# A change to a kernel

A Trainium2 kernel in raw Bass. Each change is traced through the code before it is run; then its result is given, and at the end why.

## The inputs

From the reference program:

~~~python
D_MODEL = 1024
BATCH = 1
SEQ = 256
DEPTH = 2
DEC_BATCH = 8
DEC_SEQ = 4
PAST_LEN = 1024
PAGE_SIZE = 128
N_HEADS = 16
HEAD_DIM = D_MODEL // N_HEADS
KV_HEADS = 4
HEADS_PER_KV = N_HEADS // KV_HEADS
KV_WIDTH = KV_HEADS * HEAD_DIM
ROT_DIM = HEAD_DIM // 4
ROPE_THETA = 500000.0
CMP_BLOCK = 32
SEL_BLOCK = 64
CMP_PER_SEL = SEL_BLOCK // CMP_BLOCK
TOP_N = 8
WINDOW = 512
Q_BLOCK = 64
N_BRANCH = 3
FORCE_BONUS = float(HEADS_PER_KV + 1)
NSA_IN_WIDTH = N_HEADS * HEAD_DIM + 6 * KV_WIDTH + N_BRANCH * N_HEADS
CONV_WIDTH = 3
CONV_DIM = D_MODEL
D_FF = (7 * D_MODEL) // 2
N_EXPERTS = 8
TOP_K = 2
N_ATTN_LAYERS = (DEPTH + 1) // 2
N_CONV_LAYERS = DEPTH // 2
N_DENSE_FFN = (DEPTH + 1) // 2
N_MOE_FFN = DEPTH // 2
EPS = 1e-6
kernel_name = 'nsa_shortconv_moe_hybrid_step'
~~~

The reference program's inputs, by name, type and shape:

~~~text
x_prompt: float32 [1, 256, 1024]
x_sample: float32 [8, 4, 1024]
cache_cmp_kv: float32 [1, 80, 128, 2, 4, 64]
cache_sel_kv: float32 [1, 80, 128, 2, 4, 64]
cache_win_kv: float32 [1, 8, 512, 2, 4, 64]
state_conv: float32 [1, 8, 2, 1024]
page_table: int32 [8, 8]
c_prompt: float32 [1, 1024]
c_sample: float32 [8, 1024]
w_ada: float32 [2, 1024, 6144]
b_ada: float32 [2, 6144]
g_norm_mix: float32 [2, 1024]
g_norm_ffn: float32 [2, 1024]
g_norm_final: float32 [1024]
w_nsa_in: float32 [1, 1024, 2608]
w_nsa_out: float32 [1, 1024, 1024]
w_cmp_k: float32 [1, 32, 64, 64]
pe_cmp_k: float32 [1, 32, 64]
w_cmp_v: float32 [1, 32, 64, 64]
pe_cmp_v: float32 [1, 32, 64]
w_conv_in: float32 [1, 1024, 3072]
w_conv: float32 [1, 3, 1024]
w_conv_out: float32 [1, 1024, 1024]
w_ff_gu: float32 [1, 1024, 7168]
w_ff_down: float32 [1, 3584, 1024]
w_router: float32 [1, 1024, 8]
b_router: float32 [1, 8]
w_moe_gu: float32 [1, 8, 1024, 7168]
w_moe_down: float32 [1, 8, 3584, 1024]
~~~

## The kernel

This version passes the check below. Parts that the changes do not touch are left out, as marked.

~~~python
from contextlib import ExitStack
import concourse.bass as bass
from concourse import mybir
F32 = mybir.dt.float32
F32R = mybir.dt.float32r
I32 = mybir.dt.int32
ALU = mybir.AluOpType
ACT = mybir.ActivationFunctionType
AX = mybir.AxisListType.X
D = 1024
DC = D // 128
SEQ = 256
NB, NT = 8, 4
NTOK = SEQ + NB * NT
HD = 64
FF = 3584
NE = 8
KVW = 256
PROJ = 2560
TAIL = 544
SCALE = HD ** -0.5
BIG = 1.0e30
EPS = 1e-6
RING = 6
SLOT = 2048
SLOTS_E = 128
TILES_E = 42
SPLIT = 3
HALF = SLOT // 2
SPLIT_F = 2
# ... lines 31 to 36 stand in the diff
SPLIT_AT_C = SPLIT_AT_F + TILES_F
TILES_C = 16
SPLIT_AT_M = SPLIT_AT_C + TILES_C
TOK = [(0, 128), (128, 128), (256, 32)]
CONSTS = [("ident", 128), ("causal", 256), ("rot", 128), ("ckcos", 32), ("cksin", 32), ("tcos", 24), ("tsin", 24),
          ("cmpadd", 16), ("cmpmul", 16), ("headsum", 128), ("bonus", 17), ("winmask", 4), ("newmask", 128),
          ("rowtok", 512), ("rowhead", 16), ("before", 289), ("repn", 128), ("vbdmask", 16), ("earlier", 128),
          ("ones", 128), ("iota", 128), ("valid", 3), ("eps", 1)]
AT = {}
_o = 0
for _n, _w in CONSTS:
    AT[_n] = (_o, _w)
    _o += _w
NCONST = _o
class Count:
    def __init__(self, sem):
        self.sem, self.n = sem, 0
    def inc(self, ins):
        ins.then_inc(self.sem, 1)
# ... lines 56 to 58 left out
def trunk(nc, A, O):
    with ExitStack() as ctx:
        def sb(name, shape, dt=F32):
            return ctx.enter_context(nc.sbuf_tensor(name, shape, dt))
        def sem(name):
            return ctx.enter_context(nc.semaphore(name))
        ps = ctx.enter_context(nc.psum_tensor("ps", [128, 8, 512], F32))
# ... lines 66 to 229 left out
        score = smp[:, 68:136].rearrange("p (t j) -> p t j", t=4)
# ... lines 231 to 257 left out
        s_mod_ready = sem("s_mod_ready")
# ... lines 259 to 293 left out
        s_probs_turned = sem("s_probs_turned")
        s_probsT_ready = sem("s_probsT_ready")
        s_pv_done = sem("s_pv_done")
        s_o_taken = sem("s_o_taken")
        s_bank_turned = sem("s_bank_turned")
        s_bank_act = sem("s_bank_act")
        s_bank_dve = sem("s_bank_dve")
        s_cmp_done = sem("s_cmp_done")
        s_sraw_ready = sem("s_sraw_ready")
        s_craw_ready = sem("s_craw_ready")
        s_srot_done = sem("s_srot_done")
        s_pcmp_done = sem("s_pcmp_done")
        s_crow_ready = sem("s_crow_ready")
        s_crow_turned = sem("s_crow_turned")
        s_key0_turned = sem("s_key0_turned")
        s_key0_taken = sem("s_key0_taken")
        s_rot_done = sem("s_rot_done")
        s_ck_ready = sem("s_ck_ready")
        s_seq_scores = sem("s_seq_scores")
# ... lines 313 to 318 stand in the diff
        s_group_pv = sem("s_group_pv")
        s_group_o = sem("s_group_o")
        s_wo_done = sem("s_wo_done")
        s_h_split = sem("s_h_split")
        s_ffn_silu = sem("s_ffn_silu")
        s_ffn_taken = sem("s_ffn_taken")
        s_ffn_act = sem("s_ffn_act")
        s_conv_copied = sem("s_conv_copied")
        s_state_taken = sem("s_state_taken")
        s_u_ready = sem("s_u_ready")
        s_tail_ready = sem("s_tail_ready")
        s_z_ready = sem("s_z_ready")
        s_state_in = sem("s_state_in")
        s_state_turned = sem("s_state_turned")
        s_tail_turned = sem("s_tail_turned")
        s_tail_rows = sem("s_tail_rows")
        s_kv_stored = sem("s_kv_stored")
        s_lgT_done = sem("s_lgT_done")
        s_lgT_taken = sem("s_lgT_taken")
# ... lines 338 to 377 left out
        s_modrow = sem("s_modrow")
# ... lines 379 to 388 left out
        def ada_tile():
            i = len(ada_at)
            ada_at.append(len(stream))
            w = A["w_ada"][i // 24][256 * (i % 4):256 * (i % 4) + 256, 1024 * (i // 4 % 6):1024 * (i // 4 % 6) + 1024]
            stream.append([(0, 128, w.rearrange("(k p) n -> p k n", p=128), 2)])
        for what in FIRST:
            if what == "a":
                ada_tile()
            else:
                c = len(cmp_at)
                cmp_at.append(len(stream))
                stream.append(("page", "cmp", c % 8, c // 8))
        T_GATES = len(stream)
        stream.append([(0, 128, quarter(A["w_nsa_in"][0], 0, 2560, 8, 48), 8)])
        nsa_at = []
        for i in range(2 * TILES_N):
            if i % 2 == 0:
                nsa_at.append(len(stream))
                stream.append([(0, 128, quarter(A["w_nsa_in"][0], 512 * (i // 2 % 2), 512 * (i // 4), 4, 512), 4)])
            if i in ADA_IN_N:
                ada_tile()
# ... lines 410 to 415 stand in the diff
            stream.append(("win", tau, kv))
        T_WO = len(stream)
        for ch in range(2):
            for gp in range(2):
                w = A["w_nsa_out"][0].rearrange("(g r d) n -> g d r n", g=4, r=4)
# ... lines 421 to 427 stand in the diff
            if i < 28:
                w, r0, c0 = A["w_ff_gu"][0], 512 * (i % 2), FF * (i // 2 % 2) + 512 * (i // 4)
            else:
                w, r0, c0 = A["w_ff_down"][0], 512 * ((i - 28) % 7), 512 * ((i - 28) // 7)
            stream.append([(0, 128, quarter(w, r0, c0, 4, 512), 4)])
        T_CI = len(stream)
        for jt in range(2):
            for wh in range(3):
                pair(A["w_conv_in"][0], wh * 1024 + jt * 512)
        T_CO = len(stream)
        for h in range(2):
            for ch in range(2):
                stream.append([(0, 128, quarter(A["w_conv_out"][0], 512 * h, ch * 512, 4, 512), 4)])
        T_MOE = len(stream)
        def by_pool(ent):
            return isinstance(ent, tuple) and ent[:2] == ("page", "sel") and ent[2] % 2 == 1 and ent[3] == 1
        total = [0] * RING
        need = []
        for n, ent in enumerate(stream):
# ... lines 447 to 454 left out
        for n in range(T_MOE):
            if n in ada_at:
                freed.append((s_ada_done, ada_at.index(n) + 1))
# ... lines 458 to 461 left out
                n_read += 1
                freed.append((s_pe_read, n_read))
        def wait_tile(pe, n):
            if need[n] is None:
                pe.wait_ge(s_values_in[stream[n][2] // 2], 128)
            else:
                pe.wait_ge(s_slot[n % RING], need[n])
        def wait_expert_tile(eng, e, i):
            q = (T_MOE + i) % RING
            eng.wait_ge(s_slot[q], e * (16 * TILES_E // RING) + (total[q] + 16 * (i // RING + 1)))
        def slot(n, kc=4):
            w = {2: 1024, 4: 512, 8: 48}[kc]
            return ring[:, n % RING, 0:kc * w].rearrange("p (k n) -> p k n", k=kc)
        def dst_n(ap):
            n = 1
            for d_ in ap.shape[1:]:
                n *= d_
            return n
        def turned(j, dst):
# ... lines 481 to 493 stand in the diff
        def j_keys(tau):
            return J_SEL + 16 * (tau - 1)
        def j_probs(tau):
            return J_SEL + 12 * min(tau + 1, 3) + 4 * tau
        def pages(n):
            return ring[:, n % RING, :].rearrange("p (k n) -> p k n", k=8)
        block = ctx.enter_context(nc.Block())
        @block.sync
        def _(sp):
            sp.dma_start(pgt[:], A["page_table"].rearrange("(o b) p -> o (b p)", o=1)).then_inc(s_pages_in, 16)
            page = {}
            for n, ent in enumerate(stream):
                if n == cmp_at[0]:
                    sp.wait_ge(s_pages_in, 16)
                if isinstance(ent, tuple) and ent[0] == "page":
                    _, kind, b, kv = ent
                    src = A["cache_cmp_kv"] if kind == "cmp" else A["cache_sel_kv"]
                    if kind == "cmp" or kv == 0:
                        page[b] = [sp.value_load(pgt[0:1, b * 8 + j:b * 8 + j + 1], min_val=0, max_val=src.shape[1] - 1)
# ... lines 513 to 517 left out
                if isinstance(ent, tuple) and ent[0] == "page":
                    for j in range(8):
                        sp.dma_start(pages(n)[:, j, :], src[0, bass.ds(page[b][j], 1), :, kv].rearrange("o r g d -> (o r) (g d)")
                                     ).then_inc(s_slot[n % RING], 16)
                    continue
                if isinstance(ent, tuple):
                    _, tau, kv = ent
                    for b2 in range(2):
                        sp.dma_start(pages(n)[:, 4 * b2:4 * b2 + 4, :],
                                     A["cache_win_kv"][0, 2 * tau + b2, :, kv].rearrange("(j p) g d -> p j (g d)", p=128)
# ... lines 528 to 554 left out
        def _(g):
            g.wait_ge(s_wbd_clear, 1)
            for kv, nm_ in enumerate(("w_cmp_k", "w_cmp_v")):
                for g2 in range(2):
                    g.dma_start(wbd[64 * g2:64 * g2 + 64, kv, :, 64 * g2:64 * g2 + 64],
# ... lines 560 to 604 left out
        def _(a):
# ... lines 606 to 613 left out
            for kv, nm_ in enumerate(("pe_cmp_k", "pe_cmp_v")):
                for g2 in range(2):
                    a.dma_start(rowsP[:, kv * 128 + g2 * 64:kv * 128 + g2 * 64 + 64], A[nm_][0]).then_inc(s_rows_in, 16)
# ... lines 617 to 622 left out
            def mod_rows(s):
                a.wait_ge(s_ada_done, 4 * (s + 1))
                if s:
                    a.wait_ge(s_mod_turned, s)
                a.activation(modrow[:].rearrange("p (h n) -> p h n", h=2), mod_out(s), ACT.Copy).then_inc(s_modrow, 1)
# ... lines 628 to 649 left out
            def scale_shift(n):
                lay, v = n // 2, 3 * (n % 2)
                a.wait_ge(s_mod_ready, 6 * lay + v + 2)
# ... lines 653 to 663 left out
            for c in range(16):
# ... lines 665 to 670 left out
                if c in (4, 9):
                    mod_rows(c // 5)
# ... lines 673 to 692 left out
            for t, (_, m) in enumerate(TOK):
# ... lines 694 to 696 left out
            for ct in range(4):
                for i in range(4 * ct + 2, 4 * ct + 6):
                    proj_hi(i)
                    if i in (8, 12, 16):
                        mod_rows(i // 4)
# ... lines 702 to 730 left out
            a.activation(ScP, ScP, ACT.Exp, scale=SCALE).then_inc(s_cscore_exp, 1)
            for g in range(3):
                take_key0(g)
            a.wait_ge(s_sc_shift, 1)
            a.activation(PcG, PcG, ACT.Exp, scale=SCALE).then_inc(s_sc_exp, 1)
            for g in range(3, 12):
                take_key0(g)
            for i in range(34):
                if i < 32:
                    w = 128 * (2 - i // 16)
                    a.wait_ge(s_negmax_ready, i + 1)
                    for k in range(2):
                        a.activation(Ssb[:, i % 3, k * w:k * w + w], Ssb[:, i % 3, k * w:k * w + w], ACT.Exp,
                                     bias=small[:, 8 * (i % 3) + 2 + k:8 * (i % 3) + 3 + k], scale=SCALE,
                                     accum_out=small[:, 8 * (i % 3) + 4 + k:8 * (i % 3) + 5 + k]).then_inc(s_exp_ready, 1)
                if i >= 2:
                    u = i - 2
                    w = 128 * (2 - u // 16)
                    a.wait_ge(s_probs_turned, u + 1)
# ... lines 750 to 755 stand in the diff
                a.wait_ge(s_snegmax, tau + 1)
                for k, (lo, hi) in enumerate(((0, 1056), (1056, 1600))):
                    a.activation(SS[:, lo:hi], SS[:, lo:hi], ACT.Exp, bias=small[:, 38 + k:39 + k], scale=SCALE,
                                 accum_out=small[:, 40 + k:41 + k]).then_inc(s_sexp_ready, 1)
            exps(0)
            take_keys(1)
            for tau in range(4):
                if tau:
                    a.wait_ge(s_group_pv, tau)
                take(j_probs(tau), PT[:, 0:4, :])
                take(j_probs(tau) + 2, PT[:, 8:12, :])
                if tau < 3:
                    exps(tau + 1)
                if tau < 2:
                    take_keys(tau + 2)
            a.wait_ge(s_group_pv, 4)
            squares(1, range(3))
            ffn_hi(0)
            ffn_hi(1)
            squares(1, range(3, DC))
            deviation(1)
# ... lines 777 to 784 stand in the diff
                    j = i // 4
                    a.wait_ge(s_tile_done, 2 * (SPLIT_AT_F + 4 * j + 2))
                    if j >= 2:
                        a.wait_ge(s_ffn_act, j - 1)
                    else:
                        a.wait_ge(s_h_split, 8)
                    a.activation(sgF[:, j % 2], ps[:, 0:4, 0:NTOK], ACT.Silu).then_inc(s_ffn_silu, 1)
            conv_hi(0)
            squares(2, range(4, DC))
            a.dma_start(strow, A["state_conv"][0].rearrange("b j d -> (b j) d")).then_inc(s_state_in, 16)
            deviation(2)
            conv_hi(1)
            scale_shift(2)
            for i in range(2, TILES_C):
                conv_hi(i)
                k = (i - 3) // 2
                if i % 2 == 1 and k in (0, 1, 3, 4):
                    wh, jt = k % 3, k // 3
                    a.wait_ge(s_tile_done, 2 * (SPLIT_AT_C + 2 * k + 2))
                    b0 = 4 * (k % 2)
# ... lines 805 to 876 left out
        def _(v):
            ch = Count(s_dve_chain)
            def link(ins):
                ch.inc(ins)
                ch.wait(v)
# ... lines 882 to 897 left out
            def fold(s):
                lay, k = s // 6, s % 6
                v.wait_ge(s_mod_turned, s + 1)
                m = modT[:, lay, k]
                ins = v.tensor_tensor(m.rearrange("p (j h) s -> p j h s", h=2),
                                      mod_in(s).rearrange("p h (j r) -> p j h r", j=4)[:, :, :, 0:9],
                                      b_adaT[:, lay, 8 * k:8 * k + 8].rearrange("p (j h) -> p j h", h=2).unsqueeze(3
                                                                              ).to_broadcast([128, 4, 2, 9]), ALU.add)
                if k in (1, 4):
                    link(ins)
                    g_ = (g_mixT, g_ffnT)[k // 4]
                    ins = v.scalar_tensor_tensor(out=m, in0=m, scalar=1.0, in1=g_[:, lay].unsqueeze(2).to_broadcast([128, 8, 9]),
                                                 op0=ALU.add, op1=ALU.mult)
                ins.then_inc(s_mod_ready, 1)
# ... lines 912 to 918 left out
            def sample_scale_shift(n):
                lay, k = n // 2, 3 * (n % 2)
                v.wait_ge(s_mod_ready, 6 * lay + k + 2)
# ... lines 922 to 926 left out
                for t in range(NT):
                    ins = v.tensor_tensor(hS[:, :, :, t], nS[:, :, :, t], modT[:, lay, k, :, 1:9], ALU.add)
# ... lines 929 to 933 left out
            def norm_split(n, xh, xl, half=None):
                lay, k = n // 2, 3 * (n % 2)
                v.wait_ge(s_mod_ready, 6 * lay + k + 2)
# ... lines 937 to 939 left out
                for c in range(DC + 1):
                    if c < DC:
# ... lines 942 to 946 left out
                        ins = v.tensor_tensor(hS, nS, modT[:, lay, k, c, 1:9].unsqueeze(2).to_broadcast([128, NB, NT]), ALU.add)
# ... lines 948 to 959 left out
            def residual(lay, k, src, cs=range(DC)):
                v.wait_ge(s_mod_ready, 6 * lay + k + 1)
                for c in cs:
                    y = src(c)
                    ys = small[:, 64 + 32 * (c % 2):96 + 32 * (c % 2)]
                    v.scalar_tensor_tensor(out=xT[:, c, 0:SEQ], in0=y[:, 0:SEQ], scalar=modT[:, lay, k, c, 0:1],
                                           in1=xT[:, c, 0:SEQ], op0=ALU.mult, op1=ALU.add)
# ... lines 967 to 969 left out
                    v.tensor_tensor(xT[:, c, SEQ:], xT[:, c, SEQ:], ys, ALU.add).then_inc(s_x_ready, 1)
            def raw_keys(hh):
                kv, half = hh // 2, hh % 2
                raw = (kraw, vraw)[kv]
                v.wait_ge(s_cmp_done, hh + 1)
                if half == 0:
                    link(v.tensor_copy(peb[:, kv:kv + 1], ps[:, 6, 256:257]))
                v.tensor_scalar(raw[:, half], ps[:, 6, 0:256], peb[:, kv:kv + 1], None, ALU.add).then_inc(s_sraw_ready, 1)
            def rope_cmp(dst, raw, rot, g, n, o):
# ... lines 979 to 983 left out
                return v.tensor_tensor(f(dst), f(dst), f(ckt[:, o:o + g * n]), ALU.add)
            normalize(0)
            for c in range(16):
# ... lines 987 to 998 left out
                if c in (6, 11):
                    fold(c // 7)
# ... lines 1001 to 1037 left out
            def rope(grp, upto, ts=range(3)):
                v.wait_ge(s_proj_act, upto)
                v.wait_ge(s_proj_dve, upto)
                for t in ts:
# ... lines 1042 to 1063 left out
                    for x1, x2, tv, co, si in parts:
                        v.tensor_tensor(x1, tv[0], tv[1], ALU.subtract)
                        ins = v.tensor_tensor(x2, tv[2], tv[3], ALU.add)
                    ins.then_inc(s_rope_done, 1)
                    v.wait_ge(s_rope_done, 3 * grp + t + 1)
            for i in range(2, 20):
                proj_lo(i)
                if i in (10, 14, 17):
                    fold(2 + (i - 10) // 3)
# ... lines 1073 to 1079 left out
            for t, (_, m) in enumerate(TOK):
# ... lines 1081 to 1083 left out
            for t, (_, m) in enumerate(TOK):
# ... lines 1085 to 1089 left out
            for i in range(12):
                if i == 8:
                    v.wait_ge(s_crow_turned, 1)
                    v.tensor_scalar(praw[:, 0], ps[:, 7, 0:16], peb[:, 0:1], None, ALU.add)
                    v.tensor_scalar(praw[:, 1], ps[:, 7, 16:32], peb[:, 1:2], None, ALU.add).then_inc(s_craw_ready, 1)
# ... lines 1095 to 1131 left out
            for t in range(2):
                sc = ScP[:, t, :].rearrange("p (c g n) -> p c g n", c=8, g=2)
                for g2 in range(2):
                    ins = v.tensor_tensor(sc[:, :, g2, :],
                                          ps[:, CSBANK[g2], 256 + 64 * t:320 + 64 * t].rearrange("p (c n) -> p c n", c=8),
                                          ca[:, t].unsqueeze(1).to_broadcast([128, 8, 8]), ALU.add)
            link(ins)
            link(v.tensor_reduce(mxc, s32, AX, ALU.max))
# ... lines 1140 to 1144 left out
            for t in range(4):
                ins = v.tensor_reduce(grow[:, t, :], gtmp[:, t].rearrange("p h b -> p b h"), AX, ALU.add)
            link(ins)
            link(v.tensor_reduce(mx4, PcG, AX, ALU.max))
# ... lines 1149 to 1154 left out
            link(v.tensor_reduce(smc, s32, AX, ALU.add))
            link(v.tensor_scalar_max(smc, smc, 1e-30))
            link(v.reciprocal(smc, smc))
            for t in range(2):
                gv = vP[:, t, 512:560].rearrange("p (g k r b) -> p g k r b", g=2, k=2, r=4)
                for gp in range(2):
                    for k in range(2):
                        mv = smc[:, 16 * t:16 * t + 16].rearrange("p (g r k) -> p g r k", g=2, k=2)[:, gp, :, k]
                        ins = v.tensor_tensor(mv, mv, gv[:, gp, k, :, 0], ALU.mult)
            link(ins)
            v.tensor_tensor(s32, s32, smc.unsqueeze(2).to_broadcast([128, 32, 8]), ALU.mult).then_inc(s_cprob_ready, 1)
            v.wait_ge(s_cprob_turned, 1)
            v.tensor_copy(PTc[:], ps[:, 5, 0:256].rearrange("p (t n) -> p t n", t=2)).then_inc(s_cprobT_ready, 1)
            rf = [rank[:, i].rearrange("p t j i -> p (t j) i") for i in range(2)]
            sn = selneg.rearrange("p t j -> p (t j)")
            def select(i):
                if i == 0:
                    v.wait_ge(s_sc_exp, 1)
                    link(v.tensor_reduce(sm4, PcG, AX, ALU.add))
                    link(v.reciprocal(sm4, sm4))
                    v.tensor_tensor(PcG, PcG, sm4.unsqueeze(2).to_broadcast([128, 4, 32]), ALU.mult).then_inc(s_cprobs, 1)
# ... lines 1176 to 1182 stand in the diff
                    si_ = score[:, t].unsqueeze(1).to_broadcast([128, 17, 17])
                    sj_ = score[:, t].unsqueeze(2).to_broadcast([128, 17, 17])
                    v.tensor_tensor(rank[:, 0, t], si_, sj_, ALU.is_gt)
                    link(v.tensor_tensor(rank[:, 1, t], si_, sj_, ALU.is_equal))
                    link(v.tensor_tensor(rank[:, 1, t], rank[:, 1, t], C("before").rearrange("p (j i) -> p j i", j=17), ALU.mult))
                if i == 9:
                    link(v.tensor_tensor(rf[0], rf[0], rf[1], ALU.add))
                if i == 10:
                    link(v.tensor_reduce(sn, rf[0], AX, ALU.add))
                if i == 11:
                    v.tensor_scalar(sn, sn, 7.5, -BIG, ALU.is_gt, ALU.mult)
                    link(v.tensor_tensor(PcG, PcG, grow[:, :, 0].unsqueeze(2).to_broadcast([128, 4, 32]), ALU.mult))
            for i in range(35):
                if i < 32:
                    t = 1 - i // 16
                    w = 128 * (t + 1)
                    Sv = Ssb[:, i % 3, 0:2 * w].rearrange("p (k n) -> p k n", k=2)
                    mx, nm = small[:, 8 * (i % 3):8 * (i % 3) + 2], small[:, 8 * (i % 3) + 2:8 * (i % 3) + 4]
                    v.wait_ge(s_scores_done, i + 1)
                    if i >= 3:
                        v.wait_ge(s_probs_turned, i - 2)
                    v.tensor_tensor(Sv, ps[:, i % 3, 0:2 * w].rearrange("p (k n) -> p k n", k=2),
                                    C("causal")[:, 256 - w:256].unsqueeze(1).to_broadcast([128, 2, w]), ALU.add
                                    ).then_inc(s_scores_taken, 1)
                    v.wait_ge(s_scores_taken, i + 1)
                    link(v.tensor_reduce(mx, Sv, AX, ALU.max))
                    v.tensor_scalar_mul(nm, mx, -SCALE).then_inc(s_negmax_ready, 1)
                if 1 <= i < 33:
                    u = i - 1
                    t, hh = 1 - u // 16, u % 16
                    gp, r, g2 = hh // 8, (hh // 2) % 4, hh % 2
                    w = 128 * (t + 1)
                    Sv = Ssb[:, u % 3, 0:2 * w].rearrange("p (k n) -> p k n", k=2)
                    sm, rg = small[:, 8 * (u % 3) + 4:8 * (u % 3) + 6], small[:, 8 * (u % 3) + 6:8 * (u % 3) + 8]
                    v.wait_ge(s_exp_ready, 2 * (u + 1))
                    link(v.reciprocal(rg, sm))
                    h = gp * 8 + g2 * 4 + r
                    link(v.tensor_tensor(rg, rg, vP[:, t, 512 + 3 * h + 1:512 + 3 * h + 3], ALU.mult))
                    v.tensor_tensor(Sv, Sv, rg.unsqueeze(2).to_broadcast([128, 2, w]), ALU.mult).then_inc(s_probs_ready, 1)
                if i >= 3 and (i - 3) % 2 == 1:
                    u = i - 3
                    t, c = 1 - u // 16, (u % 16) // 2
# ... lines 1225 to 1230 stand in the diff
                v.wait_ge(s_group_scores, tau + 1)
                v.tensor_tensor(SS[:, 0:1024].rearrange("p (j n) -> p j n", j=16),
                                ps[:, 0:2, :].rearrange("p a (j n) -> p (a j) n", n=64),
                                selneg[:, tau, 0:16].unsqueeze(2).to_broadcast([128, 16, 64]), ALU.add)
                v.scalar_tensor_tensor(out=SS[:, 1024:1056], in0=ps[:, 3, 0:32], scalar=selneg[:, tau, 16:17], in1=nm_,
                                       op0=ALU.add, op1=ALU.add)
                v.tensor_copy(SS[:, 1060:1568], ps[:, 2, 4:512])
                v.tensor_tensor(SS[:, 1056:1060], ps[:, 2, 0:4], C("winmask"), ALU.add)
                link(v.tensor_tensor(SS[:, 1568:1600], ps[:, 3, 32:64], nm_, ALU.add))
                v.tensor_reduce(small[:, 36:37], SS[:, 0:1056], AX, ALU.max)
                link(v.tensor_reduce(small[:, 37:38], SS[:, 1056:1600], AX, ALU.max))
                v.tensor_scalar_mul(small[:, 38:40], small[:, 36:38], -SCALE).then_inc(s_snegmax, 1)
            shift(0)
            take_keys(1)
            for tau in range(4):
                SS = SS2[tau % 2]
                v.wait_ge(s_sexp_ready, 2 * (tau + 1))
                link(v.reciprocal(small[:, 42:44], small[:, 40:42]))
                link(v.tensor_tensor(small[:, 42:44], small[:, 42:44], grow[:, tau, 1:3], ALU.mult))
# ... lines 1250 to 1266 left out
                            c0 = 128 + b2 * 64 + gp * 32 + g2 * 16
                            t0 = SEQ + (2 * tau + b2) * NT
                            ins = v.tensor_copy(oT[p_, 4 * gp:4 * gp + 4, t0:t0 + NT],
                                                ps[p_, 7, c0:c0 + 16].rearrange("p (r t) -> p r t", t=NT))
                ins.then_inc(s_group_o, 1)
            def from_wo(c):
                v.wait_ge(s_wo_done, c + 1)
                return ps[:, c % 6, :]
            v.wait_ge(s_group_o, 4)
            def ffn_lo(i):
                v.wait_ge(s_split_hi, 2 * (SPLIT_AT_F + i + 1))
                v.tensor_tensor(flo[:, i % SPLIT_F, :], ring[:, ffn_at[i] % RING, :], fhi[:, i % SPLIT_F, :].bitcast(F32),
                                ALU.subtract).then_inc(s_lo_ready, 2)
            def from_dn(c):
                v.wait_ge(s_tile_done, 2 * (SPLIT_AT_F + 28 + 7 * (c // 4 + 1)))
                return ps[:, c, :]
            residual(0, 2, from_wo, range(3))
            ffn_lo(0)
            ffn_lo(1)
            residual(0, 2, from_wo, range(3, DC))
# ... lines 1287 to 1294 stand in the diff
                    j = (i - 5) // 4
                    sg = sgF[:, j % 2]
                    v.wait_ge(s_ffn_silu, j + 1)
                    v.wait_ge(s_tile_done, 2 * (SPLIT_AT_F + 4 * j + 4))
                    v.tensor_tensor(sg, sg, ps[:, 4:8, 0:NTOK], ALU.mult).then_inc(s_ffn_taken, 1)
                    v.wait_ge(s_ffn_taken, j + 1)
                    link(v.tensor_copy(actFh[:, 4 * j:4 * j + 4, :], sg))
                    v.tensor_tensor(actFl[:, 4 * j:4 * j + 4, :], sg, actFh[:, 4 * j:4 * j + 4, :].bitcast(F32),
                                    ALU.subtract).then_inc(s_ffn_act, 1)
            def conv_lo(i):
                v.wait_ge(s_split_hi, 2 * (SPLIT_AT_C + i + 1))
                v.tensor_tensor(clo[:, i % SPLIT_F, :], ring[:, (T_CI + i) % RING, :], chi[:, i % SPLIT_F, :].bitcast(F32),
                                ALU.subtract).then_inc(s_lo_ready, 2)
            conv_lo(0)
            residual(0, 5, from_dn, range(4, DC))
            norm_split(2, cTh, cTl, lambda: conv_lo(1))
            conv_lo(2)
            link(v.memset(uP[:, :, 0:2], 0.0))
            v.wait_ge(s_state_turned, 1)
# ... lines 1314 to 1324 left out
            def outer(c):
# ... lines 1326 to 1330 left out
                for j in (1, 2):
                    v.scalar_tensor_tensor(out=ct_[:, 0:SEQ], in0=uP[:, c, j:j + SEQ], scalar=w_convT[:, j, c:c + 1],
                                           in1=ct_[:, 0:SEQ], op0=ALU.mult, op1=ALU.add)
                    link(v.scalar_tensor_tensor(out=cS, in0=uS[:, c, :, j:j + NT], scalar=w_convT[:, j, c:c + 1],
                                                in1=cS, op0=ALU.mult, op1=ALU.add))
# ... lines 1336 to 1379 left out
            v.tensor_tensor(lg[:, 0:2, :], ps[:, 7, 288:304].rearrange("p (t e) -> p t e", t=2),
                            br[:].unsqueeze(1).to_broadcast([128, 2, 8]), ALU.add)
            link(v.tensor_tensor(lg[0:32, 2, :], ps[0:32, 7, 304:312], br[0:32, :], ALU.add))
# ... lines 1383 to 1389 left out
            link(v.tensor_tensor(rkA[:], rkA[:], rkB[:], ALU.add))
            link(v.tensor_reduce(selE, rkA[:], AX, ALU.add))
# ... lines 1392 to 1394 left out
            link(v.tensor_reduce(mE[:, 0:3], lg[:], AX, ALU.max))
# ... lines 1396 to 1404 left out
            link(v.tensor_reduce(mE[:, 4:7], cw, AX, ALU.add))
# ... lines 1406 to 1410 left out
            link(v.tensor_reduce(mE[:, 12:13], ps[:, 7, 344:352], AX, ALU.max))
# ... lines 1412 to 1434 left out
            def add_share(g, c):
                v.wait_ge(s_share_done, g * 8 + (c + 1))
                v.tensor_tensor(yacc[:, c, :], yacc[:, c, :], ps[:, 6 if c < 4 else 6 + c % 2, 0:NTOK], ALU.add
# ... lines 1438 to 1442 left out
            def experts(rnd):
# ... lines 1444 to 1459 left out
                with v.Fori(0, NE) as e0:
                    e = e0 + NE * rnd
                    for i in range(TILES_E):
# ... lines 1463 to 1475 left out
                        if i == 19:
                            v.wait_ge(s_weights_turned, e + 1)
                            v.tensor_scalar(DT[:], ps[:, 7, 0:NTOK], 0.0, None, ALU.is_gt)
                            v.tensor_reduce(slotw, ps[:, 7, 0:NTOK], AX, ALU.add).then_inc(s_scatter_ready, 1)
# ... lines 1480 to 1518 left out
        def _(pe):
# ... lines 1520 to 1538 left out
            pe.wait_ge(s_x_ready, 8)
            def norm(n, cs=range(DC)):
                for c in cs:
                    if n and c == 0:
                        pe.wait_ge(s_std_ready, n)
                    pe.wait_ge(s_sq_ready, 8 * n + c + 1)
                    ins = mm(ps[:, SSBANK[n], 0:NTOK], C("ones"), nT[:, c, :], c, DC)
                    if c == 7:
                        ins.then_inc(s_ss_done, 1)
            def h_ready(n):
                pe.wait_ge(s_h_prompt, 8 * (n + 1))
                pe.wait_ge(s_h_sample, n + 1)
            def turn_mod(s):
                pe.wait_ge(s_modrow, s + 1)
                if s:
                    pe.wait_ge(s_mod_ready, s)
                for h in range(2):
                    ins = pe.transpose(mod_in(s)[:, h, :], modrow[:, 128 * h:128 * h + 128], ident)
                ins.then_inc(s_mod_turned, 1)
# ... lines 1558 to 1565 stand in the diff
                        for j in range(4):
                            c0 = 256 * j + n * h
                            out = (mod_out(s)[:, h, :] if pieces == 2 else ps[:, MOD_BANK[s], 0:256])[32 * j:32 * j + 32]
                            ins = mm(out, csP[:, kc, :], slot(ada_at[i], 2)[:, kk, c0:c0 + n], kc, 8)
                ins.then_inc(s_ada_done, 1)
            jb = [0]
            def bank_free():
                j = jb[0]
                jb[0] += 1
                back = 4 if j < J_SEL else 3
                if j >= J_SEL + 3 or 4 <= j < J_SEL:
                    q = j - back
                    pe.wait_ge(s_bank_act if q % 2 == 0 else s_bank_dve, q // 2 + 1)
                return TURN_BANK[j % 4] if j < J_SEL else 4 + (j - J_SEL) % 3
            def copied():
                pe.wait_ge(s_bank_act, (jb[0] + 1) // 2)
                pe.wait_ge(s_bank_dve, jb[0] // 2)
            def turn_cache(t):
                n = cmp_at[t]
# ... lines 1585 to 1596 left out
            for hh in range(4):
                kv, half = hh // 2, hh % 2
                for what in FIRST[7 * hh:7 * hh + 7] if hh < 2 else FIRST[14:20] if hh == 2 else FIRST[20:]:
                    if what == "a":
                        ada_step(na)
                        na += 1
                    else:
                        turn_cache(nc_)
                        if nc_ in (5, 10):
                            turn_mod(nc_ // 6)
# ... lines 1607 to 1621 left out
                for l in range(32):
                    ins = mm(ps[:, 6, 0:nblk], wbd[:, kv, l, :], Tmain[:, l, 0:nblk], l, 32)
# ... lines 1624 to 1633 left out
            pe.wait_ge(s_mod_ready, 2)
            pe.wait_ge(s_proj_split, 2)
            pe.wait_ge(s_ck_ready, 1)
            def project(ct):
# ... lines 1638 to 1642 left out
                for kc in range(8):
# ... lines 1644 to 1652 left out
                    if kc % 2 == 1:
                        ins.then_inc(s_tile_done, 1)
                        if i in (7, 11, 15):
                            turn_mod(2 + (i - 7) // 4)
                        if i in ADA_IN_N:
                            ada_step(8 + ADA_IN_N.index(i))
# ... lines 1659 to 1664 left out
            pe.wait_ge(s_mod_ready, 5)
# ... lines 1666 to 1673 left out
            for kv in range(2):
                src = Ttail[:, kv, :].rearrange("p (n l) -> p n l", l=32)
                for l in range(32):
                    ins = mm(ps[0:16, 6, 128 * kv:128 * kv + 128], src[:, :, l], wbd[:, kv, l, :], l, 32)
# ... lines 1678 to 1757 left out
            for i in range(35):
# ... lines 1759 to 1776 left out
                    ins.then_inc(s_probs_turned, 1)
                if i == 3:
                    pe.wait_ge(s_cprobs, 1)
                    mm(ps[:, 7, 0:128], C("headsum"), PcG.rearrange("p t n -> p (t n)"), 0, 1).then_inc(s_importance, 1)
                if i >= 3:
                    u = i - 3
                    t, hh = 1 - u // 16, u % 16
                    c, g2 = hh // 2, hh % 2
                    bank = 5 + (u // 2) % 2
                    pe.wait_ge(s_probsT_ready, u + 1)
                    if g2 == 0:
                        if u >= 4:
                            pe.wait_ge(s_o_taken, u // 2 - 1)
                        pe.matmul(ps[:, bank, 0:128], Vbd[:, c, :], PTc[:, t, :], start=True, stop=False,
                                  skip_group_check=True)
                    g_ = 2 * (c // 4) + g2
                    for k in range(2):
                        for kt in range(t + 1):
                            c0 = 256 * k + 64 * g_
                            ins = pe.matmul(ps[64 * g2:64 * g2 + 64, bank, 0:128], vP[:, kt, c0:c0 + 64],
# ... lines 1797 to 1802 stand in the diff
                pe.transpose(ps[:, 7, 128:256], osb, ident).then_inc(s_osb_turned, 1)
            def scores(tau):
                if tau:
                    copied()
                    pe.wait_ge(s_snegmax, tau)
                for part in range(5):
                    for b2 in range(2):
                        b = 2 * tau + b2
                        for gp in range(2):
                            o_ = slice(32 * (2 * b2 + gp), 32 * (2 * b2 + gp) + 32)
                            q_ = qbd[:, b, 32 * gp:32 * gp + 32]
                            if part == 0:
                                ins = mm(ps[o_, 0, :], q_, TS[:, tau % 2, b2, gp, 0:512], 0, 1)
                            elif part == 1:
                                ins = mm(ps[o_, 1, :], q_, TS[:, tau % 2, b2, gp, 512:1024], 0, 1)
                            elif part == 2:
                                ins = mm(ps[o_, 2, :], q_, TW[:, tau % 2, b2, gp, :], 0, 1)
                            elif part == 3:
                                ins = mm(ps[o_, 3, 0:32], q_, kTn[:, gp, 0, :], 0, 1)
# ... lines 1822 to 1884 left out
            def wo_bank(ch):
                def f(b):
                    c = 4 * ch + b
                    if c >= 6:
                        pe.wait_ge(s_x_ready, 8 + c - 5)
                    return ps[:, c % 6, 0:NTOK]
                return f
            for ch in range(2):
                dense(T_WO + 2 * ch, lambda kc: oT[:, kc, :], wo_bank(ch), s_wo_done)
            norm(1, (6, 7))
            def split_mm(out, hi, lo, xh, xl, first, last):
                pe.matmul(out, hi, xh, start=first, stop=False)
                pe.matmul(out, hi, xl, start=False, stop=False)
                return pe.matmul(out, lo, xh, start=False, stop=last)
            def w_block(hi, lo, i, k, b):
                c0 = 512 * k + 128 * b
                return hi[:, i % SPLIT_F, c0:c0 + 128], lo[:, i % SPLIT_F, c0:c0 + 128]
            for i in range(28):
                j, u, half = i // 4, (i // 2) % 2, i % 2
# ... lines 1904 to 1913 stand in the diff
                        pe.wait_ge(s_h_split, kc + 1)
                    for b in range(4):
                        ins = split_mm(ps[:, 4 * u + b, 0:NTOK], *w_block(fhi, flo, i, k, b), hTh[:, kc, :], hTl[:, kc, :],
# ... lines 1917 to 1933 stand in the diff
                for i in range(7):
                    t = 28 + 7 * ch + i
                    if t == 40:
                        norm(2, range(4))
                    pe.wait_ge(s_lo_ready, 2 * (SPLIT_AT_F + t + 1))
                    if ch == 0:
                        pe.wait_ge(s_ffn_act, i + 1)
                    for kc in range(4):
                        m = 4 * i + kc
                        for b in range(4):
                            ins = split_mm(ps[:, 4 * ch + b, 0:NTOK], *w_block(fhi, flo, t, kc, b), actFh[:, m, :], actFl[:, m, :],
                                           m == 0, m == 27)
                    ins.then_inc(s_tile_done, 2)
            norm(2, range(4, DC))
            pe.wait_ge(s_std_ready, 3)
            for i in range(12):
                k, half = i // 2, i % 2
                if i == 2:
                    pe.wait_ge(s_state_in, 16)
# ... lines 1953 to 2026 left out
            def gather(g):
                pe.wait_ge(s_picked, g + 1)
                for h in range(2):
                    for t, (_, m) in enumerate(TOK):
# ... lines 2031 to 2128 left out
def constants():
# ... lines 2130 to 2165 left out
    for tau in range(4):
# ... lines 2167 to 2182 left out
    return np.concatenate([t[n] for n, _ in CONSTS], 1)
# ... lines 2184 to 2203 left out
~~~

## The check

Each version is built for the chip and then run in the instruction-level simulator with its race detector on. The run must end, and the outputs must be finite and agree with the reference within bounds. A version can fail by a data race, a semaphore race, a deadlock, NaN or inf, wrong values, a read of memory that it has not written, or a refusal by the build. The simulator fills memory that was never written with NaN and refuses most reads of bytes that still belong to an earlier tile.

## Change 1, to the kernel above

~~~diff
--- before.py
+++ after.py
@@ -31,6 +31,7 @@
 TURN_BANK = [3, 4, 5, 7]
 FIRST = ["a", "c", "a", "c", "a", "c", "c"] * 2 + ["a", "c", "a", "c", "c", "c"] + ["c"] * 4
 ADA_IN_N = range(2, 14)
+ADA_IN_P = [5, 6, 7, 8, 14, 15, 16, 17, 23, 24, 25, 26]
 TILES_F = 42
 TILES_N = 10
 SPLIT_AT_F = TILES_N
@@ -313,6 +314,7 @@
         s_group_scores = sem("s_group_scores")
         s_cprobs = sem("s_cprobs")
         s_importance = sem("s_importance")
+        s_importance_taken = sem("s_importance_taken")
         s_snegmax = sem("s_snegmax")
         s_sexp_ready = sem("s_sexp_ready")
         s_group_probs = sem("s_group_probs")
@@ -410,6 +412,9 @@
         T_SEL = len(stream)
         tile_k, tile_v = {}, {}
         for kv, tau in ((0, 0), (0, 1), (1, 0), (0, 2), (1, 1), (0, 3), (1, 2), (1, 3)):
+            if (kv, tau) == (0, 1):
+                for _ in ADA_IN_P:
+                    ada_tile()
             (tile_k, tile_v)[kv][tau] = len(stream)
             for b in (2 * tau, 2 * tau + 1):
                 stream.append(("page", "sel", b, kv))
@@ -421,7 +426,7 @@
                 stream.append([(64 * g2, 64, w[2 * gp + g2][:, :, ch * 512:ch * 512 + 512], 4) for g2 in range(2)])
         T_FU = len(stream)
         for i in range(TILES_F):
-            if 2 <= i < 28 and i % 4 in (2, 3):
+            if 2 <= i < 16 and i % 4 in (2, 3):
                 ada_tile()
                 ada_tile()
             ffn_at.append(len(stream))
@@ -481,13 +486,13 @@
             np_, n = dst.shape[0], dst_n(dst)
             src = ps[0:np_, TURN_BANK[j % 4] if j < 64 else 4 + (j - 64) % 3, 0:n]
             return src if len(dst.shape) == 2 else src.rearrange("p (k n) -> p k n", n=dst.shape[2])
-        MOD_BANK = [0, 1, 6, 7, 6]
+        MOD_BANK = [0, 1, 6, 7, 6, 7, 7, 7]
         def mod_out(s):
-            if s < 5:
+            if s < 8:
                 return ps[:, MOD_BANK[s], 0:256].rearrange("p (h n) -> p h n", h=2)
             return ps[:, 4:6, 288:416]
         def mod_in(s):
-            if s < 5:
+            if s < 8:
                 return ps[:, MOD_BANK[s], 256:512].rearrange("p (h n) -> p h n", h=2)
             return ps[:, 0:2, 288:416]
         J_SEL = 64
@@ -750,6 +755,8 @@
                     if u >= 2:
                         a.wait_ge(s_pv_done, u - 1)
                     a.activation(PTs[:, u % 2, 0:2 * w], ps[:, 3 + u % 2, 0:2 * w], ACT.Copy).then_inc(s_probsT_ready, 1)
+                if i in (10, 19, 28):
+                    mod_rows(5 + i // 10)
             a.wait_ge(s_pv_done, 32)
             def exps(tau):
                 SS = SS2[tau % 2]
@@ -777,8 +784,8 @@
             scale_shift(1)
             for i in range(2, TILES_F):
                 ffn_hi(i)
-                if i < 28 and i % 4 == 2:
-                    mod_rows(5 + i // 4)
+                if i < 16 and i % 4 == 2:
+                    mod_rows(8 + i // 4)
                 if i == 39:
                     squares(2, range(4))
                 if i < 28 and i % 4 == 3:
@@ -1176,7 +1183,9 @@
                 if i == 4:
                     v.wait_ge(s_importance, 1)
                     link(v.memset(score[:, :, 16:17], 0.0))
-                    link(v.tensor_reduce(score[:, :, 0:16], ps[:, 7, 0:128].rearrange("p (t n c) -> p t n c", t=4, c=2), AX, ALU.add))
+                    v.tensor_reduce(score[:, :, 0:16], ps[:, 7, 0:128].rearrange("p (t n c) -> p t n c", t=4, c=2), AX, ALU.add
+                                    ).then_inc(s_importance_taken, 1)
+                    v.wait_ge(s_importance_taken, 1)
                     link(v.tensor_tensor(score, score, C("bonus").unsqueeze(1).to_broadcast([128, 4, 17]), ALU.add))
                 if 5 <= i < 9:
                     t = i - 5
@@ -1225,6 +1234,8 @@
                     v.wait_ge(s_pv_done, u + 1)
                     v.tensor_copy(oT[:, c, 128 * t:128 * t + 128], ps[:, 5 + (u // 2) % 2, 0:128]).then_inc(s_o_taken, 1)
                 select(i)
+                if i in (12, 21, 30):
+                    fold(4 + i // 10)
             def shift(tau):
                 SS = SS2[tau % 2]
                 nm_ = C("newmask").rearrange("p (t n) -> p t n", t=4)[:, tau]
@@ -1287,8 +1298,8 @@
             norm_split(1, hTh, hTl)
             for i in range(2, TILES_F):
                 ffn_lo(i)
-                if i < 32 and i % 4 == 0:
-                    fold(4 + i // 4)
+                if i < 20 and i % 4 == 0:
+                    fold(7 + i // 4)
                 if i == 38:
                     residual(0, 5, from_dn, range(4))
                 if i % 4 == 1 and 5 <= i <= 29:
@@ -1558,8 +1569,10 @@
             def ada_step(i, pieces=1):
                 s, n = i // 4, 256 // pieces
                 wait_tile(pe, ada_at[i])
-                if i % 4 == 0 and s == 4:
-                    pe.wait_ge(s_mod_ready, 3)
+                if i % 4 == 0 and s in (4, 6, 7):
+                    pe.wait_ge(s_mod_ready, 3 if s == 4 else s)
+                if i == 20:
+                    pe.wait_ge(s_importance_taken, 1)
                 for kk in range(2):
                     kc = 2 * (i % 4) + kk
                     for h in range(pieces):
@@ -1797,6 +1810,10 @@
                                             PTs[:, u % 2, (k * (t + 1) + kt) * 128:(k * (t + 1) + kt) * 128 + 128],
                                             start=False, stop=(k == 1 and kt == t), skip_group_check=True)
                     ins.then_inc(s_pv_done, 1)
+                if i in ADA_IN_P:
+                    ada_step(20 + ADA_IN_P.index(i))
+                if i in (11, 20, 29):
+                    turn_mod(4 + i // 10)
             pe.wait_ge(s_o_taken, 16)
             def turn_out(tau):
                 pe.wait_ge(s_osb_ready, tau + 1)
@@ -1904,10 +1921,10 @@
                 pe.wait_ge(s_lo_ready, 2 * (SPLIT_AT_F + i + 1))
                 if j and half == 0:
                     pe.wait_ge(s_ffn_taken if u else s_ffn_silu, j)
-                if i % 4 == 2:
-                    pe.wait_ge(s_modrow, 6 + j)
+                if i % 4 == 2 and j < 4:
+                    pe.wait_ge(s_modrow, 9 + j)
                 if j and i % 4 == 0:
-                    pe.wait_ge(s_mod_ready, 5 + j)
+                    pe.wait_ge(s_mod_ready, min(8 + j, 12))
                 for k in range(4):
                     kc = 4 * half + k
                     if i < 2:
@@ -1917,17 +1934,17 @@
                                        kc == 0, kc == 7)
                     if k == 3:
                         ins.then_inc(s_tile_done, 2)
-                    if (i % 4, k) == (0, 3):
+                    if (i % 4, k) == (0, 3) and j < 4:
                         if j:
                             pe.wait_ge(s_ffn_taken, j)
-                        ada_step(20 + 4 * j, 2)
-                        ada_step(21 + 4 * j, 2)
-                    if (i % 4, k) == (1, 1):
-                        ada_step(22 + 4 * j, 2)
-                        ada_step(23 + 4 * j, 2)
-                    if (i % 4, k) == (3, 1):
+                        ada_step(32 + 4 * j, 2)
+                        ada_step(33 + 4 * j, 2)
+                    if (i % 4, k) == (1, 1) and j < 4:
+                        ada_step(34 + 4 * j, 2)
+                        ada_step(35 + 4 * j, 2)
+                    if (i % 4, k) == (3, 1) and j < 4:
                         pe.wait_ge(s_ffn_silu, j + 1)
-                        turn_mod(5 + j)
+                        turn_mod(8 + j)
             for ch in range(2):
                 pe.wait_ge(s_ffn_taken if ch else s_ffn_silu, 7)
                 pe.wait_ge(s_mod_ready, 12)
~~~

### Trace

1. The hunks, in order.
 - `ADA_IN_P` is a new list of 12 loop indices.
 - `s_importance_taken` is a new semaphore.
 - The stream gets 12 ada tiles before the (0, 1) key pages, through `ring`, `ada_at` and `s_slot`.
 - The FFN stream places ada tiles only for i below 16.
 - `MOD_BANK` grows to 8 entries with bank 7 for s = 5, 6, 7; `mod_out` and `mod_in` switch at 8.
 - ScalarE's prompt loop calls `mod_rows(5 + i // 10)` at 10, 19, 28 (`s_ada_done`, `s_mod_turned`, `s_modrow`).
 - ScalarE's FFN calls become `mod_rows(8 + i // 4)` for i below 16.
 - `select(4)` increments and waits `s_importance_taken` in place of a link.
 - VectorE's prompt loop calls `fold(4 + i // 10)` at 12, 21, 30.
 - VectorE's FFN calls become `fold(7 + i // 4)` for i below 20.
 - `ada_step` waits `s_mod_ready` for s in (4, 6, 7), and `s_importance_taken` at i == 20.
 - TensorE's prompt loop calls `ada_step(20 + ...)` and `turn_mod(4 + i // 10)` at 11, 20, 29.
 - TensorE's FFN waits on `s_modrow` and `s_mod_ready` and its `turn_mod` are shifted by three and its ada steps by 12; all are bounded by j < 4 except the `s_mod_ready` wait, which is capped at 12.

2. Tile counts. `FIRST` holds 3 + 3 + 2 = 8 letters "a". `ADA_IN_N` has 12 members, so 20 tiles come before the prompt loop. `ADA_IN_P` adds 12, giving 32. In the FFN, i in 2, 3, 6, 7, 10, 11, 14, 15 adds two each, giving 48. That is 12 values of s times four. The FFN steps run 32 + 4*0 to 35 + 4*3 = 47, so every tile is consumed once. The total matches.

3. Ring order of the 12 new tiles. They stand behind the key pages of tau 0. ScalarE takes all twelve key0 groups before its loop (`for g in range(3, 12): take_key0(g)`), so those pages are meant to be consumed before the loop's ada steps. The slot bookkeeping keys on `n in ada_at` with `s_ada_done` at `ada_at.index(n) + 1`, and steps are issued in index order. The rest of the bookkeeping is left out; nothing printed contradicts it.

4. Bank 7 at the first new step. TensorE at i == 3 writes `ps[:, 7, 0:128]`; VectorE reads it in `select(4)`. Could `ada_step(20)` at i = 5 overwrite it? `if i == 20: pe.wait_ge(s_importance_taken, 1)` holds TensorE until the `tensor_reduce` carrying `.then_inc(s_importance_taken, 1)` completes. VectorE's trip 4 needs `s_scores_done` 5 and `s_pv_done` 2, both from TensorE trips up to 4, so this wait does not cycle. VectorE also waits on the same semaphore before adding the bonus to `score`, which replaces the removed link.

5. Accumulation in bank 7. Each step writes partitions 32j to 32j+31, columns 0:256, with the start flag at kc 0 only, over four steps at i = 5, 6, 7, 8. The Trainium skill says a first matmul clears bits over bank times quadrant, and the four groups lie in four quadrants. In the printed loop, scores use banks 0 to 2, turned probabilities 3 and 4, the products 5 and 6, and bank 7 has only the importance. That closes the first group.

6. The semaphore chain through the loop. Counts on entry: `mod_rows` ran for s = 0, 1 (c // 5 at 4 and 9) and s = 2, 3, 4 (i // 4 at 8, 12, 16). So `s_modrow` is 5. Folds 0 to 4 are due (c // 7 at 6 and 11 gives 0 and 1; 2 + (i - 10) // 3 at 10, 14, 17 gives 2, 3, 4), so `s_mod_ready` reaches 5, as does `s_mod_turned`. `s_ada_done` is 20.

7. TensorE trips: steps 20, 21, 22, 23 at i = 5, 6, 7, 8 bring `s_ada_done` to 24. At i = 11 the call is `turn_mod(4 + 11 // 10)` = `turn_mod(5)`, which waits `s_modrow` at 6 and `s_mod_ready` at 5. The next steps, 24 to 27, come only at i = 14, 15, 16, 17, and step 24 further waits `s_mod_ready` at 6.

8. VectorE trips: `fold(4 + 12 // 10)` = `fold(5)`, `fold(4 + 21 // 10)` = `fold(6)`, `fold(4 + 30 // 10)` = `fold(7)`. These three are in sequence.

9. ScalarE trips: does the argument give 5 at i = 10? 10 // 10 is 1, so `mod_rows(5 + i // 10)` is `mod_rows(6)`. At 19 it is again `mod_rows(6)`, and at 28 it is `mod_rows(7)`. The value 5 is never passed. The offset that works at 12, 21, 30 on VectorE fits with a base of 4, not 5.

10. What `mod_rows(6)` needs at ScalarE's i = 10: `a.wait_ge(s_ada_done, 4 * (s + 1))` is a wait for 28. Then `a.wait_ge(s_mod_turned, s)` asks for 6. `s_ada_done` can be at most 24 until TensorE reaches i = 14. TensorE cannot pass i = 11, because `turn_mod(5)` waits for `s_modrow` at 6 and it stands at 5. Only the activation in `mod_rows` increments `s_modrow`, and that activation is behind ScalarE's wait for 28. ScalarE therefore waits on TensorE, and TensorE waits on ScalarE.

11. Could another call lift `s_modrow`? The printed calls are those at c in (4, 9), i in (8, 12, 16), the three in this loop, and the FFN's, which follow this loop on the same ScalarE stream. Could another instruction lift `s_ada_done`? It is incremented only at the end of `ada_step`, once per call, and all remaining calls are on TensorE behind its blocked trip. The cycle stands on every schedule.

12. TensorE's other indices: 20 gives `turn_mod(6)`, and 29 gives 4 + 2 = `turn_mod(6)` again, so s = 7 would never be turned. That is a second misnumbering: `turn_mod(6)` repeated would wait only for `s_modrow` 7. It is never reached.

13. The FFN remainder. ScalarE's 8 + i // 4 at i = 2, 6, 10, 14 gives 8 to 11. VectorE's 7 + i // 4 at 4, 8, 12, 16 gives 8 to 11. TensorE's `turn_mod(8 + j)` gives 8 to 11. Those agree, and `min(8 + j, 12)` is capped at the 12 folds. This region is sound in its numbering and comes after the stall.

14. Weighing. Nothing printed before trip 10 races: the bank 7 reuse is held by `s_importance_taken`, and operand shapes follow those of earlier s. The cycle between `mod_rows(6)` waiting for `s_ada_done` 28 and `turn_mod(5)` waiting for `s_modrow` 6 is certain and is met first. The forecast is a run that stops with ScalarE and TensorE waiting on each other in the prompt loop.

Verdict before the run: it deadlocks (chance of passing: 2 in 100).

### Result

The version deadlocked.

~~~text
DeadlockException: Deadlock detected!
simulate(): machine quiescent with 5 timeline(s) still parked — deadlock:
  Core 0: PE waits for ACT, ACT waits for PE.
  The program has branches, so an instruction said to be still to come may never run.
  Core 0: PE is stuck at I-12599 (EventSemaphore, just before kernel.py:1567): s_modrow (Sem249) is 5 and must be >= 6. ACT I-5264 (Activation, kernel.py:632) would add 1, but comes 1 instruction after I-5263, where ACT is stuck; 6 more instructions would add to it.
  Core 0: ACT is stuck at I-5263 (EventSemaphore, just before kernel.py:632): s_ada_done (Sem127) is 24 and must be >= 28. PE I-12652 (Matmult, kernel.py:1533) would add 1, but comes 43 instructions after I-12599, where PE is stuck; 23 more instructions would add to it.
  Core 0: SP is stuck at I-2296 (DMACopy, kernel.py:536): s_ada_done (Sem127) is 24 and must be >= 25. PE I-12652 (Matmult, kernel.py:1533) would add 1, but comes 43 instructions after I-12599, where PE is stuck; 23 more instructions would add to it.
  Core 0: DVE is stuck at I-8074 (EventSemaphore, just before kernel.py:1213): s_scores_done (Sem158) is 12 and must be >= 13. PE I-12603 (Matmult, kernel.py:1533) would add 1, but comes 3 instructions after I-12599, where PE is stuck; 19 more instructions would add to it.
  Core 0: PL is stuck at I-20567 (FusedRegOps, just before kernel.py:590): s_ada_done (Sem127) is 24 and must be >= 31. PE I-12652 (Matmult, kernel.py:1533) would add 1, but comes 43 instructions after I-12599, where PE is stuck; 23 more instructions would add to it.
~~~

## Trying a fix

Steps 9, 10 and 12 already found it. ScalarE's first call in the prompt loop is `mod_rows(6)`, hence `s_ada_done` 24 against 28. TensorE's `turn_mod(5)` holds `s_modrow` 5 against 6. Both lists need s = 5, 6, 7; the mended trip 29 also stops repeating 6.

~~~diff
--- before.py
+++ after.py
@@ -757,5 +757,5 @@
                     a.activation(PTs[:, u % 2, 0:2 * w], ps[:, 3 + u % 2, 0:2 * w], ACT.Copy).then_inc(s_probsT_ready, 1)
                 if i in (10, 19, 28):
-                    mod_rows(5 + i // 10)
+                    mod_rows(5 + (i - 10) // 9)
             a.wait_ge(s_pv_done, 32)
             def exps(tau):
@@ -1814,5 +1814,5 @@
                     ada_step(20 + ADA_IN_P.index(i))
                 if i in (11, 20, 29):
-                    turn_mod(4 + i // 10)
+                    turn_mod(5 + (i - 11) // 9)
             pe.wait_ge(s_o_taken, 16)
             def turn_out(tau):
~~~

ScalarE now passes 5, 6, 7 at 10, 19, 28, needing `s_ada_done` 24, 28, 32, which TensorE reaches at trips 8, 17, 26. TensorE turns 5, 6, 7 at 11, 20, 29, and VectorE folds the same at 12, 21, 30. Steps 24 and 28 wait for folds already behind them. The remaining risk is a bank 7 or ring conflict resting on lines left out; the printed waits make that small. Chance of passing: 88 in 100.

The patched version passed the check.

The run confirms that the whole check passes with both lines renumbered; the patched version was not run on a chip. The patch cures the fault: each engine now passes 5, 6, 7, and no wait is added or dropped. It gives up nothing of the change. Neither hunk was tested alone, so the run does not prove that the `turn_mod` line had to change as well.

## Why change 1 failed

The rule comes from the code: a wait can be met only if the increments that it counts do not lie behind it, whether directly or through another engine that it holds up.

Before the change, the FFN trips 2, 6, 10 and so on stood four apart and were divided by four, so `mod_rows(5 + i // 4)` rose by one per call, from 5. The new trips stand nine apart but are divided by ten, and at ScalarE's first, i = 10, the quotient is already 1 where 2 // 4 was 0, so with the base left at 5 its first call is `mod_rows(6)`.

A chip would hang too: the Trainium skill's page on hangs names unsatisfiable semaphore waits as a cause.

The trace in hindsight. The forecast was right. Steps 9 and 10 decided it, by evaluating 10 // 10 and then comparing 28 with 24; the message confirms both counts and the pair of engines.

Step 12: "s = 7 would never be turned" is false. `MOD_BANK` is 7 for both 6 and 7, so a third call `turn_mod(6)` would transpose the same `modrow` into the same place and bring `s_mod_turned` to 8. What is wrong is that it waits for `s_modrow` 7, one short, so it could read `modrow` before the rows of s = 7 are written (not run). Its `s_mod_ready` 6 is one short too, but step 28 has already waited for 7 on TensorE. The patched version does not have this fault.

Step 9's last sentence holds for VectorE's trips alone. On ScalarE, a base of 4 with `i // 10` would pass 5, 5, 6 at 10, 19, 28, so a new base was not enough there.

Step 3 rested on left-out slot bookkeeping. The deadlocked run did not reach the later tiles; the patched version ran through them and passed.

To carry over. When a change spreads indexed steps over a loop and derives the index by integer division of the trip number, evaluate the expression at each listed trip on every engine, and compare the resulting waits with the increments already issued by then.
